# A change to a kernel

A Trainium2 kernel in raw Bass. Each change is traced through the code before it is run; then its result is given, and at the end why.

## The inputs

From the reference program:

~~~python
D_MODEL = 1024
BATCH = 1
SEQ = 256
DEPTH = 1
DEC_BATCH = 8
DEC_SEQ = 1
PAST_LEN = 2048
PAGE_SIZE = 128
N_HEADS = 8
HEAD_DIM = 64
ATTN_WIDTH = N_HEADS * HEAD_DIM
CONV_CH = D_MODEL // 2
CONV_WIDTH = 31
MOBA_BLOCK = 256
MOBA_TOPK = 3
Q_CHUNK = 16
D_FF = ((8 * D_MODEL // 3 + 255) // 256) * 256
EPS = 1e-6
NEG = -1e30
kernel_name = 'moba_conformer_hybrid_step'
_drawn_inputs = setup_inputs
def setup_inputs(seed: int = 0) -> dict:
    key = jax.random.key(seed)
    ks = jax.random.split(key, 24)
    f32 = jnp.float32
    n_pages = PAST_LEN // PAGE_SIZE
    n_used = DEC_BATCH * n_pages
    n_phys = n_used + max(1, n_used // 4)
    nrm = lambda k, shape, s: jax.random.normal(k, shape, f32) * s
    page_table = jax.random.permutation(ks[0], n_phys)[:n_used].reshape(DEC_BATCH, n_pages).astype(jnp.int32)
    w_in_cols = 3 * ATTN_WIDTH + 2 * CONV_CH + 2 * D_MODEL
    return {
        'x_prompt': nrm(ks[1], (BATCH, SEQ, D_MODEL), 1.0),
        'x_sample': nrm(ks[2], (DEC_BATCH, DEC_SEQ, D_MODEL), 1.0),
        'cache_k': nrm(ks[3], (n_phys, PAGE_SIZE, N_HEADS, HEAD_DIM), 1.0),
        'cache_v': nrm(ks[4], (n_phys, PAGE_SIZE, N_HEADS, HEAD_DIM), 1.0),
        'state_conv': nrm(ks[5], (DEC_BATCH, CONV_WIDTH - 1, CONV_CH), 0.5),
        'page_table': page_table,
        'c_prompt': nrm(ks[6], (BATCH, D_MODEL), 1.0),
        'c_sample': nrm(ks[7], (DEC_BATCH, D_MODEL), 1.0),
        'w_ada': nrm(ks[8], (D_MODEL, 6 * D_MODEL), 0.5 * D_MODEL ** -0.5),
        'b_ada': nrm(ks[9], (6 * D_MODEL,), 0.01),
        'g_norm1': 1.0 + nrm(ks[10], (D_MODEL,), 0.02),
        'w_in': nrm(ks[11], (D_MODEL, w_in_cols), D_MODEL ** -0.5),
        'g_q': 1.0 + nrm(ks[12], (HEAD_DIM,), 0.02),
        'g_k': 1.0 + nrm(ks[13], (HEAD_DIM,), 0.02),
        'w_attn_proj': nrm(ks[14], (ATTN_WIDTH, D_MODEL), ATTN_WIDTH ** -0.5),
        'w_dwconv': nrm(ks[15], (CONV_WIDTH, 1, CONV_CH), CONV_WIDTH ** -0.5),
        'b_dwconv': nrm(ks[16], (CONV_CH,), 0.01),
        'g_conv_ln': 1.0 + nrm(ks[17], (CONV_CH,), 0.02),
        'b_conv_ln': nrm(ks[18], (CONV_CH,), 0.01),
        'w_conv_proj': nrm(ks[19], (CONV_CH, D_MODEL), CONV_CH ** -0.5),
        'w_out': nrm(ks[20], (D_MODEL, D_MODEL), D_MODEL ** -0.5),
        'g_norm2': 1.0 + nrm(ks[21], (D_MODEL,), 0.02),
        'w_ffn_in': nrm(ks[22], (D_MODEL, 2 * D_FF), D_MODEL ** -0.5),
        'w_ffn_out': nrm(ks[23], (D_FF, D_MODEL), D_FF ** -0.5),
    }
def setup_inputs(seed=0):
    import zlib
    import numpy as np
    out = dict(_drawn_inputs(seed))
    spreads = {}
    factors = {'b_ada': 2.866,
     'g_norm1': 2.821,
     'g_q': 18.507,
     'g_k': 7.813,
     'b_dwconv': 8.0,
     'g_conv_ln': 23.495,
     'b_conv_ln': 48.583,
     'g_norm2': 8.0}
    for name, (base, spread) in spreads.items():
        noise = np.random.default_rng([zlib.crc32(name.encode()), seed]).standard_normal(out[name].shape)
        drawn = base * np.exp(spread * noise) if base else spread * noise
        out[name] = __import__('jax').numpy.asarray(drawn.astype(out[name].dtype))
    for name, factor in factors.items():
        out[name] = (out[name] * factor).astype(out[name].dtype)
    return out
~~~

## The kernel

This version passes the check below. Parts that the changes do not touch are left out, as marked.

~~~python
from contextlib import ExitStack
import concourse.bass as bass
from concourse import mybir
F32 = mybir.dt.float32
F32R = mybir.dt.float32r
I32 = mybir.dt.int32
U32 = mybir.dt.uint32
ALU = mybir.AluOpType
ACT = mybir.ActivationFunctionType
AX = mybir.AxisListType
P = 128
D = 1024
KD = D // P
S = 256
B = 8
R = S + B
H, DH = 8, 64
A = H * DH
AT = A // P
C = 512
CT = C // P
TAPS = 31
DFF = 2816
FT = DFF // P
# ... lines 25 to 30 left out
NB = 8
# ... lines 32 to 35 left out
NEG = -1e30
FAR = 1e33
SLOT = 4096
# ... lines 39 to 46 stand in the diff
         + [f"fout{n}" for n in range(KD)])
UNITS = ([(f"{name}{t}", slot, t, 0, 4) for name, slot in (("cp", "conv"), ("ap", "attn")) for t in range(8)]
         + [(f"o{t}", f"out{t // 4}", t % 4, 0, KD) for t in range(8)]
         + [(f"f{4 * n + e}", f"fin{n}", (0, 2, 1, 3)[e], 0, KD) for n in range(FT // 2) for e in range(4)]
         + [(f"y{t}", f"fout{t}", 0, k, min(k + 8, FT)) for t in range(KD) for k in range(0, FT, 8)])
UNIT_RING = 4
AHEAD = UNIT_RING - 1
FIRST_OUT, FIRST_FFN = 2 * KD, 3 * KD
# ... lines 55 to 57 left out
TOGETHER = 3
PLACE = dict(zip(SLOTS, [0, 1, 2, 0, 1, 2, 0, 1] + [n % 2 for n in range(B - 1)]))
PLACE.update(conv=2, attn=1, mod4=0, mod5=0, out0=3, mod6=2, out1=4, mod7=0, mod8=2, mod9=0, mod10=3, mod11=4)
PLACE.update({name: (1, 2, 0)[n % 3] for n, name in enumerate(x for x in SLOTS if x[0] == "f")})
# ... lines 62 to 74 stand in the diff
    if _u == LAST_UNIT["fout4"]:
        FILLS += ["y00", "y10", "y20"]
FILLS += ["y01", "y11", "y21"]
NUMBER = {name: n for n, name in enumerate(FILLS)}
SPLITS = ([("q", t, f"q{t}") for t in range(1, 4)] + [(x, t, f"{x}{t}") for x in "kv" for t in range(4)]
          + [("glu", 0, "a0"), ("glu", 2, "b0"), ("glu", 1, "a1"), ("glu", 3, "b1")])
SPLIT = {name: n for n, (_, _, name) in enumerate(SPLITS)}
ON_POOL = tuple(name for _, _, name in SPLITS if name != "q2")
ON_DVE = tuple(name for _, _, name in SPLITS if name not in ON_POOL)
# ... lines 84 to 95 stand in the diff
            y_prompt, y_sample, k_prompt, v_prompt, conv_prompt, k_sample, v_sample, conv_sample):
    with ExitStack() as ctx:
        def sb(name, shape, dt=F32):
# ... lines 99 to 110 left out
        hT = sb("hT", [P, KD, R])
# ... lines 112 to 116 left out
        ident = sb("ident", [P, P])
# ... lines 118 to 136 left out
        sown = sb("sown", [P, B, H])
# ... lines 138 to 143 left out
        gate = sb("gate", [H, NB])
# ... lines 145 to 171 left out
        vnat = sb_early("vnat", [P, 2, A])
        u = sb_early("u", [P, CT, TAPS - 1 + R])
        sb_early("gap", [P, 8])
        gates = sb_early("gates", [P, 16, R])
# ... lines 176 to 190 left out
        qT, kT, vT = qkvT[:, 0:4, :], qkvT[:, 4:8, :], qkvT[:, 8:12, :]
        vrow = vT[32:32 + B, :, :].rearrange("p t r -> p (t r)")[:, 0:A]
# ... lines 193 to 199 left out
        knat = oT[:, :, :].rearrange("p t r -> p (t r)")[:, 0:2 * A].rearrange("p (t n) -> p t n", t=2)
        afterconv = cprod[:, :, :].rearrange("p a n -> p (a n)")
        ctn = afterconv[0:TAPS - 1 + B, 0:C]
        krow = pvm[0:B, :]
# ... lines 204 to 240 left out
        consts = sem("consts")
# ... lines 242 to 244 left out
        acc_full = sem("acc_full")
# ... lines 246 to 254 left out
        so_ready, u_ready = sem("so_ready"), sem("u_ready")
# ... lines 256 to 274 left out
        stored = sem("stored")
# ... lines 276 to 279 left out
        def when_full(eng, name):
            eng.wait_ge(acc_full, NUMBER[name] + 1)
            return bank_of(name)
        def freed(ins, name):
            return ins.then_inc(acc_free[NUMBER[name] % 2], 1)
        def wait_freed(eng, name):
            eng.wait_ge(acc_free[NUMBER[name] % 2], NUMBER[name] // 2 + 1)
# ... lines 287 to 289 left out
        def unit(u):
            _, slot, t, k0, k1 = UNITS[u]
# ... lines 292 to 295 left out
        def unit_place_free(eng, u):
            if u >= UNIT_RING:
                name, _, _, _, k1 = UNITS[u - UNIT_RING]
                if name[0] == "y" and k1 < FT:
                    parts = sum(1 for x in UNITS[:u - UNIT_RING + 1] if x[0][0] == "y" and x[4] < FT)
                    eng.wait_ge(part_used, parts)
                else:
                    eng.wait_ge(acc_full, NUMBER[name] + 1)
        def split_tile(name):
            slot, t, _ = SPLITS[SPLIT[name]]
            n = PLACE[slot]
            cols = slice(P * t, P * t + P)
            return (wring[:, n, :].rearrange("p (k n) -> p k n", k=KD)[:, :, cols],
                    wrest[:, n, :].rearrange("p (k n) -> p k n", k=KD)[:, :, cols], phi[:, SPLIT[name] % PRE_RING, :, :])
# ... lines 310 to 317 stand in the diff
                dst = slot_at(name)
                before = BEFORE[name]
# ... lines 320 to 326 left out
                if before is not None:
                    if before[:3] == "ada":
                        sp.wait_ge(ada_used, int(before[3:]) + 1)
                    elif before in LAST_UNIT:
# ... lines 331 to 333 left out
                    else:
                        sp.wait_ge(acc_full, NUMBER[LAST_FILL[before]] + 1)
                full = dst.rearrange("p (k n) -> p k n", k=KD)
                kind, num = name.rstrip("0123456789"), int(name[len(name.rstrip("0123456789")):] or 0)
                def cols(w, c0, n_):
                    return w[:, c0:c0 + n_].rearrange("(k p) n -> p k n", p=P)
                glu0 = 3 * A
                if kind == "ada":
                    parts = [(dst.rearrange("p (k n) -> p k n", k=2),
                              w_ada[2 * P * num:2 * P * num + 2 * P, 0:2 * D].rearrange("(k p) n -> p k n", p=P))]
                elif kind == "mod":
                    parts = [(full, cols(w_ada, 512 * num, 512))]
                elif kind in ("q", "k", "v"):
                    parts = [(full, cols(w_in, A * "qkv".index(kind), A))]
                elif kind == "glu":
# ... lines 349 to 358 stand in the diff
                elif kind == "out":
                    parts = [(full, cols(w_out, 512 * num, 512))]
                elif kind == "fin":
                    c0 = 256 * num
                    parts = [(full[:, :, 0:256], cols(w_ffn_in, c0, 256)),
                             (full[:, :, 256:512], cols(w_ffn_in, DFF + c0, 256))]
                else:
                    parts = [(dst[:, 0:FT * P].rearrange("p (k n) -> p k n", k=FT), cols(w_ffn_out, P * num, P))]
                if len(parts) == 1:
                    (d, s), half = parts[0], parts[0][0].shape[1] // 2
                    parts = [(d[:, 0:half, :], s[:, 0:half, :]), (d[:, half:, :], s[:, half:, :])]
                for d, s in parts:
# ... lines 371 to 379 left out
            for e in range(2):
                for t in range(3):
                    wait_freed(sp, f"y{t}{e}")
                    half = slice(512 * e, 512 * e + 512)
                    dst = y_prompt[0, t * P:(t + 1) * P, half] if t < 2 else y_sample[:, 0, half]
                    sp.dma_start(dst, yn[0:dst.shape[0], t, half]).then_inc(stored, 16)
            sp.wait_ge(stored, 16 * 15)
        @block.gpsimd
        def _(pool):
# ... lines 389 to 395 left out
            g.affine_select(out=ident[:, :], in_=ident[:, :], compare_op=ALU.not_equal, fill=1.0,
                            base=0, pattern=[[-1, P]], channel_multiplier=1).then_inc(consts, 1)
            pool.wait_ge(consts, 1)
# ... lines 399 to 404 left out
            g.memset(halves[DH:P, DH:P], 1.0).then_inc(consts, 1)
            pool.wait_ge(consts, 2)
# ... lines 407 to 462 left out
            g.memset(u[:, :, 0:TAPS - 1], 0.0).then_inc(consts, 1)
            def gather(dst, cache, full, b, c):
                g.indirect_dma_start(
                    out=dst.rearrange("p j n -> p (j n)"), out_offset=None,
                    in_=cache.rearrange("n (r j) h d -> (n r) (j h d)", j=PC),
                    in_offset=bass.IndirectOffsetOnAxis(ap=rowof[:, b, c:c + 1], axis=0)).then_inc(full, 16)
# ... lines 469 to 473 left out
            def gather_v(b, c):
                if b >= 1:
                    pool.wait_ge(v_used, CH * (b - 1) + c + 1)
                gather(vring[:, PC * c:PC * c + PC, :], cache_v, v_full[c], b, c)
# ... lines 478 to 486 left out
            pool.wait_ge(acc_full, NUMBER["vec"] + 1)
# ... lines 488 to 492 left out
            for name in ON_POOL:
# ... lines 494 to 496 left out
                if name == "k0":
                    gather_k(1)
# ... lines 499 to 508 stand in the diff
                add_taps(b, 0)
                if b == 0:
                    pool.wait_ge(acc_full, NUMBER["b1"] + 1)
                    gather_v(0, 1)
                else:
                    for c in range(CH):
                        gather_v(b, c)
# ... lines 516 to 520 left out
        def _(act):
            def func(out, in_, f, **kw):
                return nc.scalar.activation(out, in_, f, **kw)
# ... lines 524 to 527 left out
            act.wait_ge(consts, 2)
            bank = when_full(act, "c")
            freed(func(cT[:, :, 0:B + 1], bank[:, 0:KD * (B + 1)].rearrange("p (k b) -> p k b", k=KD), ACT.Copy), "c")
            def mod_rows(n):
# ... lines 532 to 534 left out
                func(mrow[:, n % 2, :], modrow_bank, ACT.Copy).then_inc(mod_copied, 1)
# ... lines 536 to 546 left out
            act.dma_start(conv_sample[:, 0:TAPS - 2, :], state_conv[:, 1:TAPS - 1, :]).then_inc(stored, 16)
# ... lines 548 to 550 left out
            for m in range(2):
                func(firstrows[:, P * m:P * m + P], modbank[m][:, 0:P], ACT.Copy).then_inc(rows_of_mod, 1)
# ... lines 553 to 561 left out
            def high(name):
                slot, _, _ = SPLITS[SPLIT[name]]
                w, _, part = split_tile(name)
                act.wait_ge(w_full[PLACE[slot]], 32 * LOADS[slot])
                if SPLIT[name] >= PRE_RING:
                    act.wait_ge(acc_full, NUMBER[SPLITS[SPLIT[name] - PRE_RING][2]] + 1)
                func(part, w, ACT.Copy).then_inc(phi_ready, 1)
# ... lines 569 to 573 left out
            for t in range(KD):
# ... lines 575 to 577 left out
                func(hhi[:, t, :], hT[:, t, :], ACT.Copy).then_inc(hhi_ready, 1)
# ... lines 579 to 590 left out
            func(qsq, qT[:, :, S:R], ACT.Square).then_inc(qsq_ready, 1)
# ... lines 592 to 599 left out
            act.wait_ge(consts, 3)
            func(qsplit[32:32 + B, :], psS[32:32 + B, :], ACT.Copy).then_inc(qs_ready, 1)
            func(qsplit[0:B, :], psS[0:B, :], ACT.Copy).then_inc(qs_ready, 1)
            func(snat, psS[0:B, :].rearrange("p (a n) -> p a n", a=2), ACT.Copy).then_inc(qs_ready, 1)
# ... lines 604 to 618 left out
            high("v3")
            raw("v", 2)
            high("a0")
            high("b0")
            raw("v", 3)
            for name in ("a1", "b1"):
                high(name)
            def rows_out(name, dst):
                bank = when_full(act, name)
                freed(func(dst, bank[0:dst.shape[0], :], ACT.Copy), name)
            def glu(name, t):
                bank = when_full(act, f"{name}{t}")
                if name == "a":
# ... lines 632 to 658 stand in the diff
                    if n == 1:
                        act.wait_ge(u_ready, t + 1)
                        func(cvT[:, t, 0:S], u[:, t, 0:S], ACT.Identity, scale=taps[:, 0, t:t + 1],
# ... lines 662 to 664 left out
                    func(cprod[:, i % CONV_RING, :], u[:, t, n:n + S], ACT.Copy, scale=taps[:, n, t:t + 1])\
                        .then_inc(prod_ready, 1)
            def split_weights(u):
                if u < len(UNITS):
                    w, place, n, full = unit(u)
                    act.wait_ge(*full)
                    unit_place_free(act, u)
                    func(whi[:, place, 0:n, :], w, ACT.Copy).then_inc(whi_ready, 1)
            def conv_rows():
# ... lines 674 to 677 left out
                act.wait_ge(stored, 16 * 9)
                for t in range(CT):
                    act.wait_ge(cv_ready, t + 1)
                    func(chi[:, t, :], cvT[:, t, :], ACT.Copy).then_inc(rhi_ready, 1)
            def values(b):
                act.wait_ge(v_used, CH * (b + 1))
                func(pvm[:, :], pv[:, :], ACT.Copy).then_inc(pvm_ready, 1)
# ... lines 685 to 688 left out
                for e in range(2):
                    rows = slice(DH * e, DH * e + DH)
                    func(oT[rows, :, S + b], pvT[rows, e:H:2], ACT.Copy).then_inc(o_ready, 1)
            for b in range(B):
# ... lines 693 to 695 left out
                    for n in range(AHEAD):
                        split_weights(n)
                tap_products(b, 0)
# ... lines 699 to 721 stand in the diff
                act.wait_ge(pp_ready, b)
                func(prT[:, :], psT[:, 0:384], ACT.Copy).then_inc(pc_ready, 1)
                tap_products(b, 2)
                if b == B - 2:
                    act.wait_ge(conv_added, CT * (TAPS - 1))
                    bank = when_full(act, "ct")
                    freed(func(ctn[:, :], bank[0:TAPS - 1 + B, :], ACT.Copy), "ct")
                    wait_freed(act, "ct")
                    act.dma_start(conv_prompt[0], ctn[0:TAPS - 1, :]).then_inc(stored, 16)
                    act.dma_start(conv_sample[:, TAPS - 2, :], ctn[TAPS - 1:, :]).then_inc(stored, 16)
                if b == 0:
                    act.wait_ge(stored, 16 * 7)
                if b == B - 1:
# ... lines 735 to 742 stand in the diff
            def split_row(t, ready):
                act.wait_ge(ready, t + 1)
                func(xhi[:, t, :], hT[:, t, :], ACT.Copy).then_inc(xhi_ready, 1)
            for n_unit, (name, _, _, _, k1) in enumerate(UNITS):
# ... lines 747 to 750 left out
                if n_unit == 5:
                    act.wait_ge(ownt_ready, 2)
                    act.wait_ge(po_ready, B)
                    for t in range(AT):
                        func(ahi[:, t, :], oT[:, t, :], ACT.Copy).then_inc(rhi_ready, 1)
# ... lines 756 to 784 left out
        def _(dve):
# ... lines 786 to 795 left out
            dve.wait_ge(consts, 1)
# ... lines 797 to 806 left out
            v.tensor_reduce(quad[:, :], ident[:, :].rearrange("p (e r) -> p e r", e=QU), AX.X, ALU.add).then_inc(sel_ready, 1)
# ... lines 808 to 854 left out
            v.tensor_tensor(hT[:, :, S:R], hT[:, :, S:R], gs[:, :, 1:B + 1], ALU.mult).then_inc(gs1_ready, 1)
# ... lines 856 to 860 left out
            for t in range(KD):
                dve.wait_ge(hhi_ready, t + 1)
                v.tensor_tensor(hlo[:, t, :], hT[:, t, :], hhi[:, t, :].bitcast(F32), ALU.subtract).then_inc(hlo_ready, 1)
# ... lines 864 to 870 left out
            v.scalar_tensor_tensor(qsn, qT[:, :, S:R], vec[:, V_GQ:V_GQ + 1], qroot, ALU.mult, ALU.mult).then_inc(qsn_ready, 1)
# ... lines 872 to 915 left out
            def own_scores():
                wait_freed(dve, "ks")
                step(v.tensor_tensor(ownp.rearrange("p (a n) -> p a n", a=2), snat, krow.rearrange("p (a n) -> p a n", a=2), ALU.mult))
                step(v.tensor_reduce(soq[:, 0, 0:H], ownp.rearrange("p (h d) -> p h d", d=DH), AX.X, ALU.add))
                v.tensor_tensor(soq[:, 1, :].rearrange("p (b h) -> p b h", b=B),
                                soq[:, 0, 0:H].unsqueeze(1).to_broadcast([B, B, H]),
                                ident[0:B, 0:B].unsqueeze(2).to_broadcast([B, B, H]), ALU.mult).then_inc(so_ready, 1)
            def gated_glu(t):
                wait_freed(dve, f"a{t}")
                wait_freed(dve, f"b{t}")
                v.tensor_tensor(u[:, t, TAPS - 1:], u[:, t, TAPS - 1:], cvT[:, t, :], ALU.mult).then_inc(u_ready, 1)
            def samples_convolution():
                dve.wait_ge(conv_added, CT * (TAPS - 1))
# ... lines 929 to 932 left out
                v.tensor_tensor(cvT[:, :, S:R], cvT[:, :, S:R], cvs[:, :, :], ALU.add).then_inc(ln_c, 1)
# ... lines 934 to 949 left out
            def conv_branch(t):
# ... lines 951 to 954 left out
                freed(v.tensor_tensor(hT[:, t, :], bank[:, 0:R], gates[:, 8 + t, :], ALU.mult), f"cp{t}")
            for b in range(B):
# ... lines 957 to 963 left out
                gm = gate[:, :].unsqueeze(1).to_broadcast([H, NB, NB])
                gn = gate[:, :].unsqueeze(2).to_broadcast([H, NB, NB])
                if b >= 1:
                    multiply_next(0)
                dve.wait_ge(gs_ready, b + 1)
# ... lines 969 to 977 stand in the diff
                at_pr = mark(v.scalar_tensor_tensor(pr[:, :], distm[:, :], slopes[:, b:b + 1], psS[:, 0:384],
                                                    ALU.mult, ALU.add))
                dve.wait_ge(gate_ready, b + 1)
                at_gate = mark(v.tensor_copy(gate[:, :], gate_))
# ... lines 982 to 989 left out
                if b == 0:
                    wait_freed(dve, "so")
# ... lines 992 to 998 left out
                v.scalar_tensor_tensor(pen[:, :, :], gate[:, :].unsqueeze(2).to_broadcast([H, NB, H]), float(TOPK),
# ... lines 1000 to 1002 left out
                if b == B - 1:
                    wait_freed(dve, "lnv")
# ... lines 1005 to 1008 left out
                dve.wait_ge(dve_step, at_s1)
                v.tensor_reduce(m1, s1[:, :, :].rearrange("p g h -> p h g"), AX.X, ALU.max).then_inc(m1_ready, 1)
                add_up_next(1)
                if j == 0 and 0 < i < CT - 1:
                    gated_glu(i + 1)
                dve.wait_ge(pe_ready, 2 * b + 2)
                v.reciprocal(prin, psum_).then_inc(prin_ready, 1)
                dve.wait_ge(m1t_ready, b + 1)
                at_nmx = mark(v.tensor_reduce(nmx, turned_, AX.X, ALU.max, negate=True))
# ... lines 1018 to 1023 stand in the diff
                    samples_convolution()
                dve.wait_ge(mb_ready, b + 1)
                v.tensor_tensor(s1[:, :, :], s1[:, :, :], spread_max.unsqueeze(1).to_broadcast([P, PG + 1, H]),
# ... lines 1027 to 1057 left out
                if b == 0:
                    dve.wait_ge(stored, 16 * 7)
            for t in range(1, KD):
# ... lines 1061 to 1068 left out
                if t == 5:
# ... lines 1070 to 1073 left out
                    for k in range(AT):
                        dve.wait_ge(rhi_ready, CT + k + 1)
                        v.tensor_tensor(alo[:, k, :], oT[:, k, :], ahi[:, k, :].bitcast(F32), ALU.subtract)\
                            .then_inc(rlo_ready, 1)
            dve.wait_ge(rlo_ready, CT + AT)
# ... lines 1079 to 1082 left out
            for t in range(KD):
# ... lines 1084 to 1090 left out
                v.tensor_tensor(hT[:, t, :], hT[:, t, :], gated, ALU.add).then_inc(mix_ready, 1)
                if t >= 1:
                    split_row(t - 1, 0)
            def gated_add(name, gt, t, out_sem):
# ... lines 1095 to 1098 left out
                v.tensor_tensor(xT[:, t, S:R], xT[:, t, S:R], cvs[:, 0, :], ALU.add).then_inc(out_sem, 1)
# ... lines 1100 to 1120 left out
            for t in range(KD):
                v.tensor_tensor(hT[:, t, 0:S], xT[:, t, 0:S], rstd[:, 0:S], ALU.mult).then_inc(scaled, 1)
# ... lines 1123 to 1126 left out
            dve.wait_ge(stored, 16 * 9)
            for n_unit in range(FIRST_FFN, len(UNITS)):
# ... lines 1129 to 1131 left out
                name, _, _, _, k1 = UNITS[n_unit]
# ... lines 1133 to 1147 left out
        def _(pe):
            mm = nc.tensor.matmul
            def bank_for(name):
                n = NUMBER[name]
                if n >= 2 and name not in ("f2", "f3"):
                    pe.wait_ge(acc_free[n % 2], n // 2)
                return bank_of(name)
            def slot_ready(name, k=KD):
                n = PLACE[name]
                pe.wait_ge(w_full[n], 32 * LOADS[name])
                width = FT * P if k == FT else SLOT
                return slot_at(name)[:, 0:width].rearrange("p (k n) -> p k n", k=k)
            pe.wait_ge(consts, 1)
# ... lines 1161 to 1165 left out
            ins.then_inc(acc_full, 1)
            def sums(name, src, nk, lhsT=ones):
# ... lines 1168 to 1170 left out
                ins.then_inc(acc_full, 1)
# ... lines 1172 to 1182 left out
            def mod_turned(n):
# ... lines 1184 to 1186 left out
                nc.tensor.transpose(modcol_bank, mrow[:, n % 2, :], ident[:, :]).then_inc(mod_turned_full, 1)
# ... lines 1188 to 1199 left out
            for t in range(KD):
# ... lines 1201 to 1203 left out
                nc.tensor.transpose(bank[:, S:R], xn[0:B, 2, P * t:P * t + P], ident[0:B, 0:B]).then_inc(acc_full, 1)
            pe.wait_ge(consts, 2)
# ... lines 1206 to 1213 left out
            nc.tensor.transpose(bank[:, V_ROWS:V_ROWS + TAPS * CT], tapn, ident[0:TAPS * CT, 0:TAPS * CT]).then_inc(acc_full, 1)
            pe.wait_ge(st_in, 32)
            for e in range(2):
# ... lines 1217 to 1222 left out
                ins.then_inc(acc_full, 1)
# ... lines 1224 to 1232 left out
            ins.then_inc(acc_full, 1)
            def tile(name, w, t, src, k0=0, k1=KD):
                bank = bank_for(name) if k0 == 0 else acc[NUMBER[name] % 2]
                for k in range(k0, k1):
                    if name == "q0" and k < H_BY_DVE:
                        pe.wait_ge(h_ready, k + 1)
                    elif name == "q0":
                        pe.wait_ge(h_by_act, k - H_BY_DVE + 1)
                    ins = mm(bank[:, 0:R], w[:, k, P * t:P * t + P], src[:, k, :], start=k == 0, stop=k == KD - 1)
                if k1 == KD:
                    ins.then_inc(acc_full, 1)
            def split(name, k0=0, k1=KD):
                _, low, high = split_tile(name)
                who, done = (ON_POOL, rest_by_pool) if name in ON_POOL else (ON_DVE, rest_by_dve)
                pe.wait_ge(done, who.index(name) + 1)
                bank = bank_for(name) if k0 == 0 else acc[NUMBER[name] % 2]
                for k in range(k0, k1):
                    if name == "q1":
                        pe.wait_ge(hlo_ready, k + 1)
                    mm(bank[:, 0:R], high[:, k, :], hlo[:, k, :], start=k == 0, stop=False)
                    mm(bank[:, 0:R], low[:, k, :], hhi[:, k, :], start=False, stop=False)
                    ins = mm(bank[:, 0:R], high[:, k, :], hhi[:, k, :], start=False, stop=k == KD - 1)
                if k1 == KD:
                    ins.then_inc(acc_full, 1)
            def to_rows(name, src, c0, n):
                bank = bank_for(name)
                for t in range(4):
                    ins = nc.tensor.transpose(bank[0:n, P * t:P * t + P], src[:, t, c0:c0 + n], ident[:, :])
                ins.then_inc(acc_full, 1)
# ... lines 1262 to 1267 left out
            def prompt_scores(h):
# ... lines 1269 to 1271 left out
                mm(psS[:, P:384], qT[rws, t, P:S], kT[rws, t, 0:S], start=True, stop=True).then_inc(ps_ready, 1)
# ... lines 1273 to 1276 left out
            def spread_norm(n):
# ... lines 1278 to 1284 left out
                for e in range(2 if n < 2 else 1):
                    first, width = (4 * n + 2 * e, S) if n < 2 else (2 * n + 4, R)
# ... lines 1287 to 1298 left out
            mm(chain[:, 0:32], halves[:, :], qsq.rearrange("p t b -> p (t b)"), start=True, stop=True).then_inc(qsq_summed, 1)
# ... lines 1300 to 1315 left out
            split("k3")
            head_sums(5)
            split("v0", k1=4)
            head_sums(6)
            split("v0", k0=4)
            head_sums(7)
            spread_query(1)
            split("v1")
            split("v2")
            split("v3", k1=4)
            for n in range(4):
                spread_norm(n)
# ... lines 1328 to 1343 stand in the diff
            pe.wait_ge(sel_ready, 2)
            pe.wait_ge(chain_zero, 1)
            def split_unit(u, hi, lo, ready=None):
                name, _, _, k0, k1 = UNITS[u]
                place, nk = u % UNIT_RING, {"y": FT, "c": CT, "a": AT}.get(name[0], KD)
                pe.wait_ge(wlo_ready, u + 1)
                bank = bank_for(name) if k0 == 0 else acc[NUMBER[name] % 2]
                for k in range(k0, k1):
                    if ready is not None:
                        pe.wait_ge(ready[0], ready[1] + k + 1)
                    mm(bank[:, 0:R], whi[:, place, k - k0, :], lo[:, k, :], start=k == 0, stop=False)
                    mm(bank[:, 0:R], wlo[:, place, k - k0, :], hi[:, k, :], start=False, stop=False)
                    ins = mm(bank[:, 0:R], whi[:, place, k - k0, :], hi[:, k, :], start=False, stop=k == nk - 1)
                ins.then_inc(acc_full if k1 == nk else part_used, 1)
# ... lines 1358 to 1378 left out
            for b in range(B):
# ... lines 1380 to 1383 left out
                if b == 0:
                    to_rows("kn0", kT, 0, P)
                    to_rows("kn1", kT, P, P)
# ... lines 1387 to 1389 left out
                for c in range(CH):
                    ins = mm(gate_[:, QU * c:QU * c + QU], stepof[:, c, :], gsT[:, :], start=True, stop=True)
                ins.then_inc(gate_ready, 1)
                if b == 0:
                    pe.wait_ge(so_ready, 1)
                    bank = bank_for("so")
                    mm(bank[:, 0:B * H], ones[0:B, :], soq[:, 1, :], start=True, stop=True).then_inc(acc_full, 1)
                if b + 2 < B:
                    spread_query(b + 2)
# ... lines 1399 to 1407 stand in the diff
                for e in range(QU):
# ... lines 1409 to 1427 stand in the diff
                for t in range(3):
                    ins = nc.tensor.transpose(psT[:, P * t:P * t + P], pr[:, P * t:P * t + P], ident[:, :])
                ins.then_inc(pt_ready, 1)
                if b == B - 2:
# ... lines 1432 to 1454 stand in the diff
                mm(chain[:, 0:R], ones[:, :], sq[:, 0, :], start=True, stop=True).then_inc(ss2_ready, 1)
            weigh_values(B - 1)
# ... lines 1457 to 1459 left out
            for t in range(2, KD):
                conv_unit(t)
                if t == 4:
                    pe.wait_ge(ownrow_ready, 1)
                    for k in range(AT):
                        ins = mm(ownT[:, B * k:B * k + B], vrow[:, P * k:P * k + P], ident[32:32 + B, 32:32 + B],
# ... lines 1466 to 1476 left out
            first = range(FIRST_FFN, FIRST_FFN + TOGETHER)
# ... lines 1478 to 1480 left out
            for k in range(KD):
                pe.wait_ge(xlo_ready, KD + k + 1)
                for n, bank in zip(first, banks):
# ... lines 1484 to 1487 left out
                    if k == KD - 1:
                        ins.then_inc(acc_full, 1)
# ... lines 1490 to 1492 left out
            for n in range(FIRST_FFN + 2 * FT, len(UNITS)):
                name, _, _, _, k1 = UNITS[n]
# ... lines 1495 to 1521 left out
~~~

## The check

Each version is built for the chip and then run in the instruction-level simulator with its race detector on. The run must end, and the outputs must be finite and agree with the reference within bounds. A version can fail by a data race, a semaphore race, a deadlock, NaN or inf, wrong values, a read of memory that it has not written, or a refusal by the build. The simulator fills memory that was never written with NaN and refuses most reads of bytes that still belong to an earlier tile. The race detector takes semaphore waits and drains, with what follows from them, as order. Queue order serves between TensorE's matmuls and transposes, except in the row-tile case below; on another engine it does not order a compute instruction's write after an earlier compute instruction's read, whatever the distance. It also counts as data races, when nothing orders them, two engines on one PSUM bank and 32-partition quadrant, reads included; two matmuls from different row tiles of one tiling mode into one bank and quadrant; and two Pool instructions in which different Q7 cores both read or both write the same 16 partitions, the cores being counted from each operand's start partition. A wait on an engine's compute instruction covers its earlier compute instructions. Most reads of SBUF or PSUM bytes last written under another tensor's name are refused, padding included.

## Change 1, to the kernel above

~~~diff
--- before.py
+++ after.py
@@ -39,8 +39,8 @@
 RING = 3
 K_RING = 3
 V_ADA, V_G1, V_G2, V_BDW, V_GLN, V_BLN, V_GQ, V_GK, V_ROWS = 0, 48, 56, 64, 68, 72, 76, 77, 78
-THIRD = {0: "a2", 1: "b2", 2: "a3", 3: "b3", 4: "g10", 5: "g13"}
-FIRST_GATE = (0, 2, 4, 6, 8, 11, 14)
+TURN_TILES = (("a0", "b0", "a1", "b1"), ("a2", "a3", "b2"), ("b3", "g0", "g1"), ("g2", "g3", "g4"), ("g5", "g6", "g7"),
+              ("g8", "g9", "g10"), ("g11", "g12", "g13"), ("g14", "g15"))
 SLOTS = (["ada0", "ada1", "ada2", "ada3", "q", "k", "v", "glu"] + [f"mix{n}" for n in range(B - 1)]
          + ["conv", "attn", "mod4", "out0", "mod5", "mod6", "out1", "mod7", "mod8", "mod9"]
          + ["fin0", "mod10", "fin1", "mod11", "fin2"] + [f"fin{n}" for n in range(3, FT // 2)]
@@ -62,13 +62,17 @@
 BEFORE = {name: next((x for x in reversed(SLOTS[:n]) if PLACE[x] == PLACE[name]), None) for n, name in enumerate(SLOTS)}
 LOADS = {name: sum(1 for x in SLOTS[:n + 1] if PLACE[x] == PLACE[name]) for n, name in enumerate(SLOTS)}
 FILLS = (["c"] + [f"x{t}" for t in range(8)] + ["vec", "st0", "st1", "adt"]
-         + [f"{x}{t}" for x in "qkv" for t in range(4)] + ["a0", "b0", "vn0", "vn1", "vs", "ks", "kn0", "kn1", "so", "a1", "b1"])
-for _b in range(B - 1):
-    FILLS.append(f"g{FIRST_GATE[_b]}")
+         + [f"{x}{t}" for x in "qkv" for t in range(4)]
+         + ["ks", "kn0", "kn1", "so", "a0", "b0", "vn0", "vn1", "vs", "a1", "b1"])
+for _b in range(1, B):
+    FILLS.append(TURN_TILES[_b][0])
     if _b == B - 2:
         FILLS += ["ct", "lnm"]
-    FILLS.append(f"g{FIRST_GATE[_b] + 1}")
-    FILLS.append(THIRD.get(_b, "lnv"))
+    FILLS.append(TURN_TILES[_b][1])
+    if _b == B - 2:
+        FILLS.append("lnv")
+    if _b < B - 1:
+        FILLS.append(TURN_TILES[_b][2])
 for _u, (_name, _, _, _k0, _) in enumerate(UNITS):
     if _k0 == 0:
         FILLS.append(_name)
@@ -84,12 +88,11 @@
 PRE_RING = 4
 H_BY_DVE = 5
 LAST_FILL = {"q": "q3", "k": "k3", "v": "v3", "glu": "b1"}
-for _b in range(B - 1):
-    LAST_FILL[f"mix{_b}"] = THIRD.get(_b, f"g{FIRST_GATE[_b] + 1}")
+for _b in range(1, B):
+    LAST_FILL[f"mix{_b - 1}"] = TURN_TILES[_b][-1]
 CONV_RING = 4
 CONV_LOOPS = 6
-CONV_PART = CT * (TAPS - 1) // CONV_LOOPS
-CONV_SPLIT = (6, 6, 8)
+CONV_PARTS = ((0, 0, 10),) + ((7, 7, 8),) * (CONV_LOOPS - 1)
 def program(nc, x_prompt, x_sample, cache_k, cache_v, state_conv, page_table, c_prompt, c_sample,
             w_ada, b_ada, g_norm1, w_in, g_q, g_k, w_attn_proj, w_dwconv, b_dwconv,
             g_conv_ln, b_conv_ln, w_conv_proj, w_out, g_norm2, w_ffn_in, w_ffn_out,
@@ -310,8 +313,8 @@
         def conv_part(b, part):
             if b >= CONV_LOOPS:
                 return range(0)
-            first = CONV_PART * b + sum(CONV_SPLIT[:part])
-            return range(first, first + CONV_SPLIT[part])
+            first = sum(sum(parts) for parts in CONV_PARTS[:b]) + sum(CONV_PARTS[b][:part])
+            return range(first, first + CONV_PARTS[b][part])
         @block.sync
         def _(sp):
             def load(name):
@@ -349,10 +352,16 @@
                     parts = [(full[:, :, 0:2 * P], cols(w_in, glu0, 2 * P)),
                              (full[:, :, 2 * P:4 * P], cols(w_in, glu0 + C, 2 * P))]
                 elif kind == "mix":
-                    wide = P * (3 if THIRD.get(num, "")[:1] == "g" else 2)
-                    parts = [(full[:, :, 0:wide], cols(w_in, glu0 + 2 * C + P * FIRST_GATE[num], wide))]
-                    if num < 4:
-                        parts.append((full[:, :, 2 * P:3 * P], cols(w_in, glu0 + C * (num % 2) + P * (num // 2 + 2), P)))
+                    gate0 = glu0 + 2 * C
+                    if num == 0:
+                        parts = [(full[:, :, 0:2 * P], cols(w_in, glu0 + 2 * P, 2 * P)),
+                                 (full[:, :, 2 * P:3 * P], cols(w_in, glu0 + C + 2 * P, P))]
+                    elif num == 1:
+                        parts = [(full[:, :, 0:P], cols(w_in, glu0 + C + 3 * P, P)),
+                                 (full[:, :, P:3 * P], cols(w_in, gate0, 2 * P))]
+                    else:
+                        wide = P * len(TURN_TILES[num + 1])
+                        parts = [(full[:, :, 0:wide], cols(w_in, gate0 + P * (3 * num - 4), wide))]
                 elif kind in ("conv", "attn"):
                     w = w_conv_proj if kind == "conv" else w_attn_proj
                     parts = [(dst.rearrange("p (k n) -> p k n", k=4), w.rearrange("(k p) n -> p k n", p=P))]
@@ -499,10 +508,9 @@
                 if name == "v0":
                     pool.wait_ge(acc_full, NUMBER[LAST_FILL["k"]] + 1)
                     gather_k(2)
+                    gather_v(0, 0)
                 if name == "v2":
                     gather_k(3)
-                if name == "v3":
-                    gather_v(0, 0)
                 if name == "b1":
                     gather_k(4)
             for b in range(B):
@@ -632,27 +640,34 @@
                     freed(func(u[:, t, TAPS - 1:], bank[:, 0:R], ACT.Copy), f"a{t}")
                 else:
                     freed(func(cvT[:, t, :], bank[:, 0:R], ACT.Sigmoid), f"b{t}")
-            glu("a", 0)
-            glu("b", 0)
-            for name, dst in (("vn0", vnat[:, 0, :]), ("vn1", vnat[:, 1, :])):
-                rows_out(name, dst)
-            bank = when_full(act, "vs")
-            freed(func(vrow, bank[32:32 + B, :], ACT.Copy), "vs")
-            rows_out("ks", krow)
-            for name, dst in (("kn0", knat[:, 0, :]), ("kn1", knat[:, 1, :])):
-                rows_out(name, dst)
-            bank = when_full(act, "so")
-            freed(func(sown[:, :, :].rearrange("p b h -> p (b h)"), bank[:, 0:B * H], ACT.Copy), "so")
-            wait_freed(act, "kn0")
-            wait_freed(act, "kn1")
-            for t in range(2):
-                act.dma_start(v_prompt[0, t * P:(t + 1) * P].rearrange("p h d -> p (h d)"), vnat[:, t, :]).then_inc(stored, 16)
-                act.dma_start(k_prompt[0, t * P:(t + 1) * P].rearrange("p h d -> p (h d)"), knat[:, t, :]).then_inc(stored, 16)
-            act.dma_start(k_sample.rearrange("b o h d -> b (o h d)"), krow).then_inc(stored, 16)
-            act.dma_start(v_sample.rearrange("b o h d -> b (o h d)"), vrow).then_inc(stored, 16)
-            def gate(n):
-                bank = when_full(act, f"g{n}")
-                freed(func(gates[:, n, :], bank[:, 0:R], ACT.Sigmoid), f"g{n}")
+            def keys_out():
+                rows_out("ks", krow)
+                for name, dst in (("kn0", knat[:, 0, :]), ("kn1", knat[:, 1, :])):
+                    rows_out(name, dst)
+                wait_freed(act, "kn0")
+                wait_freed(act, "kn1")
+                for t in range(2):
+                    act.dma_start(k_prompt[0, t * P:(t + 1) * P].rearrange("p h d -> p (h d)"), knat[:, t, :])\
+                        .then_inc(stored, 16)
+                act.dma_start(k_sample.rearrange("b o h d -> b (o h d)"), krow).then_inc(stored, 16)
+            def values_out():
+                for name, dst in (("vn0", vnat[:, 0, :]), ("vn1", vnat[:, 1, :])):
+                    rows_out(name, dst)
+                bank = when_full(act, "vs")
+                freed(func(vrow, bank[32:32 + B, :], ACT.Copy), "vs")
+                for name in ("vn0", "vn1", "vs"):
+                    wait_freed(act, name)
+                for t in range(2):
+                    act.dma_start(v_prompt[0, t * P:(t + 1) * P].rearrange("p h d -> p (h d)"), vnat[:, t, :])\
+                        .then_inc(stored, 16)
+                act.dma_start(v_sample.rearrange("b o h d -> b (o h d)"), vrow).then_inc(stored, 16)
+            def tile_out(name):
+                t = int(name[1:])
+                if name[0] == "g":
+                    bank = when_full(act, name)
+                    freed(func(gates[:, t, :], bank[:, 0:R], ACT.Sigmoid), name)
+                else:
+                    glu(name[0], t)
             def tap_products(b, part):
                 for i in conv_part(b, part):
                     t, n = i // (TAPS - 1), 1 + i % (TAPS - 1)
@@ -699,23 +714,27 @@
                 if b >= 1:
                     values(b - 1)
                 else:
-                    glu("a", 1)
+                    keys_out()
+                    bank = when_full(act, "so")
+                    freed(func(sown[:, :, :].rearrange("p b h -> p (b h)"), bank[:, 0:B * H], ACT.Copy), "so")
                 act.wait_ge(pb_ready, b + 1)
                 for t, (c0, c1) in enumerate(((0, P), (P, 384))):
                     func(pr[:, c0:c1], pr[:, c0:c1], ACT.Exp, bias=pmx[:, t:t + 1],
                          accum_out=psum_[:, t:t + 1]).then_inc(pe_ready, 1)
                 if b == 0:
-                    glu("b", 1)
-                elif b <= 4:
-                    glu("ab"[1 - j], (b - 1) // 2 + 2)
-                elif b - 1 in THIRD:
-                    gate(int(THIRD[b - 1][1:]))
+                    tile_out("a0")
+                elif b >= 2:
+                    tile_out(TURN_TILES[b - 1][2])
                 tap_products(b, 1)
                 act.wait_ge(prin_ready, b + 1)
                 for t, (c0, c1) in enumerate(((0, P), (P, 384))):
                     func(pr[:, c0:c1], pr[:, c0:c1], ACT.Copy, scale=prin[:, t:t + 1]).then_inc(pn_ready, 1)
-                if b < B - 1:
-                    gate(FIRST_GATE[b])
+                if b == 0:
+                    tile_out("b0")
+                    values_out()
+                    tile_out("a1")
+                else:
+                    tile_out(TURN_TILES[b][0])
                 act.wait_ge(s2_ready, b + 1)
                 func(s1[:, :, :], s1[:, :, :], ACT.Exp).then_inc(e_ready, 1)
                 act.wait_ge(pt_ready, b + 1)
@@ -735,8 +754,7 @@
                     conv_rows()
                 act.wait_ge(pp_ready, b + 1)
                 func(oT[DH * j:DH * j + DH, i, 0:S], psO[DH * j:DH * j + DH, 0:S], ACT.Copy).then_inc(po_ready, 1)
-                if b < B - 1:
-                    gate(FIRST_GATE[b] + 1)
+                tile_out("b1" if b == 0 else TURN_TILES[b][1])
                 if b == B - 2:
                     root("lnv", C, lnf)
             values(B - 1)
@@ -969,9 +987,6 @@
                 v.tensor_copy(gsT[:, :], sums_).then_inc(gst_ready, 1)
                 if b == 0:
                     own_scores()
-                    dve.wait_ge(consts, 3)
-                    gated_glu(0)
-                    dve.wait_ge(u_ready, 1)
                 add_up_next(0)
                 dve.wait_ge(ps_ready, b + 1)
                 dve.wait_ge(pt_ready, b)
@@ -1018,6 +1033,10 @@
                 dve.wait_ge(dve_step, at_nmx)
                 v.tensor_scalar(dg, ident[0:H, 0:H], nmx, None, ALU.mult).then_inc(dg_ready, 1)
                 multiply_next(2)
+                if b == 0:
+                    dve.wait_ge(consts, 3)
+                    gated_glu(0)
+                    dve.wait_ge(u_ready, 1)
                 if b == B - 1:
                     scale_rows()
                 if b == 6:
@@ -1328,16 +1347,15 @@
             split("v3", k0=4)
             for n in range(4, 6):
                 spread_norm(n)
-            split("a0")
-            split("b0")
-            wait_freed(pe, "v2")
-            wait_freed(pe, "v3")
-            to_rows("vn0", vT, 0, P)
-            to_rows("vn1", vT, P, P)
-            bank = bank_for("vs")
-            for t in range(4):
-                ins = mm(bank[32:32 + B, P * t:P * t + P], vT[:, t, S:R], ident[:, :], start=True, stop=True)
-            ins.then_inc(acc_full, 1)
+            def values_to_rows():
+                wait_freed(pe, "v2")
+                wait_freed(pe, "v3")
+                to_rows("vn0", vT, 0, P)
+                to_rows("vn1", vT, P, P)
+                bank = bank_for("vs")
+                for t in range(4):
+                    ins = mm(bank[32:32 + B, P * t:P * t + P], vT[:, t, S:R], ident[:, :], start=True, stop=True)
+                ins.then_inc(acc_full, 1)
             pe.wait_ge(norm_read, 6)
             to_rows("ks", kT, S, B)
             prompt_scores(0)
@@ -1399,9 +1417,9 @@
                 if b >= 1:
                     turn_values(b - 1)
                 else:
-                    split("a1")
-                if b - 1 in THIRD:
-                    tile(THIRD[b - 1], mix, 2, hT, k0=4, k1=7)
+                    split("a0")
+                if b >= 2:
+                    tile(TURN_TILES[b - 1][2], mix, 2, hT, k0=4, k1=7)
                 pe.wait_ge(pen_ready, b + 1)
                 blocks = pen[:, :, :].rearrange("p (c e) h -> p e c h", e=QU)
                 mm(mask_, posal[:, 0, :], posal[:, 1, :], start=True, stop=False)
@@ -1409,19 +1427,24 @@
                     ins = mm(mask_.rearrange("p (c j h) -> p c j h", c=CH, h=H), inquad[0:H, e, :],
                              blocks[:, e].unsqueeze(2).to_broadcast([H, CH, PC, H]), start=False, stop=e == QU - 1)
                 ins.then_inc(mask_ready, 1)
-                if b - 1 in THIRD:
-                    tile(THIRD[b - 1], mix, 2, hT, k0=7)
+                if b >= 2:
+                    tile(TURN_TILES[b - 1][2], mix, 2, hT, k0=7)
                 if b == 0:
-                    split("b1")
+                    split("b0")
+                    values_to_rows()
                 pe.wait_ge(m1_ready, b + 1)
                 nc.tensor.transpose(turned_, m1, ident[:, :]).then_inc(m1t_ready, 1)
-                if b < B - 1:
-                    mix, first = slot_ready(f"mix{b}"), FIRST_GATE[b]
-                    tile(f"g{first}", mix, 0, hT, k1=4)
+                if b == 0:
+                    split("a1", k1=4)
+                else:
+                    mix = slot_ready(f"mix{b - 1}")
+                    tile(TURN_TILES[b][0], mix, 0, hT, k1=4)
                 pe.wait_ge(dg_ready, b + 1)
                 mm(spread_max, ones[0:H, :], dg, start=True, stop=True).then_inc(mb_ready, 1)
-                if b < B - 1:
-                    tile(f"g{first}", mix, 0, hT, k0=4)
+                if b == 0:
+                    split("a1", k0=4)
+                else:
+                    tile(TURN_TILES[b][0], mix, 0, hT, k0=4)
                 pe.wait_ge(pn_ready, 2 * b + 2)
                 pe.wait_ge(po_ready, b)
                 pe.wait_ge(o_ready, 2 * b)
@@ -1432,23 +1455,27 @@
                     to_rows("ct", u, S, TAPS - 1 + B)
                     pe.wait_ge(ln_c, 1)
                     sums("lnm", cvT, CT)
-                if b < B - 1:
-                    tile(f"g{first + 1}", mix, 1, hT, k1=5)
+                if b == 0:
+                    split("b1", k1=5)
+                else:
+                    tile(TURN_TILES[b][1], mix, 1, hT, k1=5)
                 pe.wait_ge(es_ready, b + 1)
                 mm(spread_sum, ones[:, :], es, start=True, stop=True).then_inc(tot_ready, 1)
                 rws, vcols = slice(DH * j, DH * j + DH), slice(DH * b, DH * b + DH)
                 pe.wait_ge(pc_ready, b + 1)
                 mm(psO[rws, 0:S], vnat[:, 0, vcols], prT[:, 0:S], start=True, stop=False)
                 mm(psO[rws, P:S], vnat[:, 1, vcols], prT[:, S:384], start=False, stop=True).then_inc(pp_ready, 1)
-                if b < B - 1:
-                    tile(f"g{first + 1}", mix, 1, hT, k0=5)
+                if b == 0:
+                    split("b1", k0=5)
+                else:
+                    tile(TURN_TILES[b][1], mix, 1, hT, k0=5)
                 if b + 1 < B:
                     if b == B - 2:
                         pe.wait_ge(ln_c, 2)
                         sums("lnv", lnsq, CT)
                     prompt_scores(b + 1)
-                if b in THIRD:
-                    tile(THIRD[b], mix, 2, hT, k1=4)
+                if 1 <= b < B - 1:
+                    tile(TURN_TILES[b][2], mix, 2, hT, k1=4)
             def square_sum():
                 pe.wait_ge(x2_sq, KD - 1)
                 pe.wait_ge(mod_added, 6)
~~~

### Trace

1. Hunks in order.
- Tables: `TURN_TILES` replaces `THIRD`/`FIRST_GATE`. FILLS is reordered, so `NUMBER`, bank parity and the `acc_free`/`acc_full` thresholds change.
- `LAST_FILL` for mix slots; `CONV_PARTS` (10, then 22 per turn).
- `conv_part`: prefix sums.
- SP: mix column ranges into `wring`.
- Pool: `gather_v(0, 0)` moves from v3 to v0.
- ACT: `keys_out`, `values_out`, `tile_out`; new places for the `u`, `cvT`, `vnat`, `krow`, `knat` and `gates` writes and for the stores on `stored`.
- DVE: `gated_glu(0)` moves after `multiply_next(2)`.
- PE: a0, b0, the v rows, a1 and b1 move into turn 0; gate tiles move one turn later.

2. Do FILLS and PE issue agree? Numbers: c 0, x 1-8, vec 9, st 10-11, adt 12, q 13-16, k 17-20, v 21-24, ks 25, kn0 26, kn1 27, so 28, a0 29, b0 30, vn0 31, vn1 32, vs 33, a1 34, b1 35.
- Turn 1: a2 36, a3 37, b2 38. Turn 2: b3 39, g0 40, g1 41. Turn 5 ends g10 50.
- Turn 6: g11 51, ct 52, lnm 53, g12 54, lnv 55, g13 56. Turn 7: g14 57, g15 58. cp0 is 59.
- PE issues ks before the loop, then kn0, kn1, so, `split("a0")`, `split("b0")`, `values_to_rows()`, a1, b1. Turns 1 to 6 each issue their first tile, their second, then a third opened at the end and finished next turn; turn 7 issues only its two.
- In turn 6 `sums("lnv", ...)` precedes the opening of g13. The orders match, and unit parity is unchanged because the total is unchanged.

3. Does each tile read its own columns?
- mix0 holds a2, a3 from `glu0 + 2 * P`, and b2 at place 2.
- mix1 holds b3 from `glu0 + C + 3 * P`, then g0, g1.
- mix2 starts at gate 3*2-4 = 2. mix6 starts at 14 with width 2P, giving g14, g15.
- Every load is two DMAs, either two parts or one part halved, so `32 * LOADS` holds.
- Turn 2 finishes b2 before `mix = slot_ready("mix1")`, so the Python name still means mix0. Closed.

4. Are slots reloaded too early? mix2 follows mix0 and waits for b2, `LAST_FILL["mix0"]`; mix1 follows glu and waits for b1. Both waits follow the last PE reader. attn waits for g13 and mod4 for g15, both filled in turn 7.

5. SP is one queue: could conv come too late? mix6 waits for mix4's last fill, g10, now finished in turn 6; conv follows it.
- `split_weights(n)` for the first units needs conv. Its turn is fixed by lines 693-695, left out.
- At the start of turn 7 the load can proceed, since g10 has filled by then. At the start of turn 6, ACT would wait before `values(5)` while PE's `turn_values(5)` may need that copy before finishing g10. The printed lines do not decide this.

6. Turn 0 cycles, first half.
- ks is evacuated by `keys_out`, which releases `own_scores`, hence `so_ready`. PE's so bank needs kn0 freed, which ACT does without needing so. kn1 needs ks freed.
- a0 needs kn1 freed. b0 needs so freed, which ACT does before waiting on `pb_ready`.
- vn0 needs a0 freed: `tile_out("a0")` comes after the two Exp instructions, and their input comes from DVE before m1. No cycle.

7. Turn 0, second half.
- ACT scales pr after `prin_ready`, frees b0, then drains vn0, vn1, vs.
- DVE computes prin right after `pe_ready`. It then needs `m1t_ready`; PE reaches that transpose after `values_to_rows`. vs needs vn0 freed, which ACT reaches from prin alone.
- PE opens a1 (34, needing vn1 freed), waits `dg_ready`, and finishes a1. DVE raised dg before `gated_glu(0)`, so the moved wait on a0/b0 cannot stop dg. ACT then frees a1.
- b1 (35) needs vs freed, already done.

8. Pool waits `NUMBER["b1"] + 1` = 36 before its later taps, and b1 now ends behind `pc_ready`. Could ACT's ten products block it?
- `tap_products(0, 2)` follows the prT copy that raises `pc_ready`, so PE can pass that wait and finish b1 while ACT waits on the ring.
- `es_ready` is the other wait. Its DVE line is left out, but `e_ready` comes from ACT before the taps. No cycle in the printed lines.

9. Convolution counts: turn 0 covers 0-9, turn 1 10-31, turn 2 32-53, turn 3 54-75, turn 4 76-97, turn 5 98-119; the total 120 equals `CT * (TAPS - 1)`.
- Tile 0 starts in turn 0 part 2, after `gated_glu(0)`; ACT has already passed `s2_ready`, which DVE raises later.
- Tile 1 starts at i=30 in turn 1 part 2. The place of `gated_glu(1)` is left out.
- Tile 2 starts at 60 in turn 3, and its gating is in turn 2, with b2 freed after Exp. Part 1 of turn 4 ends at 89, and tile 3 starts in part 2, after its gating.

10. Are the stores complete and ordered? Stores: one early conv_sample, three keys, three values, so 7 by `16 * 7`.
- `keys_out` waits kn0 and kn1 freed, covering ks (25, the same parity as kn1).
- `values_out` waits vn0, vn1 and vs, so the DMAs follow the ACT writes by semaphore.
- oT, the home of knat, is written only after `act.wait_ge(stored, 16 * 7)`; pvm, the home of krow, only in turn 1.

11. Is vnat ready for psO? PE waits `pc_ready`, raised by an ACT compute instruction after `values_out`, and a wait on it covers ACT's earlier compute instructions. The vrow write into vT waits for the vs fill, the last of the turning reads.

12. Late gates: g14 and g15 read hT in turn 7. `conv_branch` overwrites hT only from the cp fills, which PE issues after g15. cp0 needs g14 freed and cp1 needs g15 freed; cp6 and cp7 read gates 14 and 15 behind those. Ordered.

13. Does the earlier `gather_v(0, 0)` write live bytes? vring's placement is left out.
- At v3 Pool could have inherited k3's fill through `high("v3")`: index 10 less 4 is 6, which is k3. At v0 the explicit `LAST_FILL["k"]` wait gives that same PE event.
- Other inherited ACT progress remains unseen. Chunk 1 keeps its b1 wait.

14. Turn 6 cycles: ct needs g10 freed, lnm needs g11 freed, g12 needs ct freed, and ACT reaches ct after the prT copy. lnv waits `ln_c` 2. g13 needs g12 freed after `pp_ready`, which PE has already issued. ACT's `root` drains lnv before turn 7. This closes.

15. The printed lines show no fault. The riskiest access is the b=0 read of the late vnat, closed by `pe.wait_ge(pc_ready, b + 1)`. The remaining doubts are the unseen turn of the first weight split and the aliasing behind the longer-lived split operands. The forecast is a pass.

Verdict before the run: it passes the check (chance of passing: 73 in 100).

### Result

The version passed the check. It also gave the right result on a Trainium2 chip.

## Why change 1 passed

A near version deadlocked:

~~~text
DeadlockException: Deadlock detected!
simulate(): machine quiescent with 39 timeline(s) still parked — deadlock:
  core 0 I-1011: parked on SemWait { wait: SyncWait { sync_type: semaphore, id: 170, ant_name: Some("prin_ready"), wait_mode: sem_ge_imm, wait_value: Some(1), wait_reg: None }, receive_overhead_ns: 8 }
  core 0 I-2086: parked on SemWait { wait: SyncWait { sync_type: semaphore, id: 131, ant_name: Some("acc_free0"), wait_mode: sem_ge_imm, wait_value: Some(16), wait_reg: None }, receive_overhead_ns: 7 }
[cut]
~~~

From that version to this one:

~~~diff
--- before.py
+++ after.py
@@ -1027,8 +1027,4 @@
                 if j == 0 and 0 < i < CT - 1:
                     gated_glu(i + 1)
-                if b == 0:
-                    dve.wait_ge(consts, 3)
-                    gated_glu(0)
-                    dve.wait_ge(u_ready, 1)
                 dve.wait_ge(pe_ready, 2 * b + 2)
                 v.reciprocal(prin, psum_).then_inc(prin_ready, 1)
@@ -1038,4 +1034,8 @@
                 v.tensor_scalar(dg, ident[0:H, 0:H], nmx, None, ALU.mult).then_inc(dg_ready, 1)
                 multiply_next(2)
+                if b == 0:
+                    dve.wait_ge(consts, 3)
+                    gated_glu(0)
+                    dve.wait_ge(u_ready, 1)
                 if b == B - 1:
                     scale_rows()
~~~

In turn 0 ACT frees b0 late. It passes `act.wait_ge(prin_ready, b + 1)`, scales `pr`, and only then runs `tile_out("b0")`. On DVE, `gated_glu(0)` waits for that release through `wait_freed(dve, f"b{t}")`. The call must therefore stand behind `v.reciprocal(prin, psum_).then_inc(prin_ready, 1)` in DVE's queue. This version puts it after `multiply_next(2)`, past both `prin_ready` and `dg_ready`.

The near version had the same block just before `dve.wait_ge(pe_ready, 2 * b + 2)`. There DVE waited for b0's release while ACT waited for DVE's reciprocal. The message fits: one instruction is parked on `prin_ready` at 1, ACT's turn-0 wait. Another is parked on `acc_free0` at 16. b0 is fill 30, so `wait_freed` asks for 30 // 2 + 1 = 16 on semaphore 0. PE's `bank_for("vn1")`, fill 32, asks for the same value, so I-2086 is likely one of these two; the message does not name its engine.

The deciding rule comes from the code: the instruction that raises a semaphore to a count must not queue behind a wait whose release needs that same count. In the kernel before the change, ACT ran `glu("b", 0)` ahead of the turn loop, so the early gating was safe there.

The trace in hindsight. The forecast was right. Step 7 decided it: DVE computes `prin` right after `pe_ready`, ACT frees b0 after `prin_ready`, and `gated_glu(0)` comes later, so no cycle forms. Step 6 had cleared a0, which is freed after the two Exp instructions. The PE line of step 1 is false: a1 and b1 already stood in turn 0, and g0 to g3 and g5 move two turns later, not one. No later step rests on it. The last step named the late `vnat` read as riskiest, although the near run broke at the gating.

The pass settles, for the simulator, the doubts of step 5 (turn of the first weight split), step 9 (place of `gated_glu(1)`) and step 13 (`vring` placement), all resting on left-out lines; the chip's right result is separate evidence.

To carry over. When a bank's drain moves behind a semaphore wait on one engine, check that the engine raising that semaphore does so before its own wait for the drained bank, including any consumer block moved with it.
